# A change to a kernel

A Trainium2 kernel in Tile. Each change is traced through the code before it is run; then its result is given, and at the end why.

## The inputs

From the reference program:

~~~python
D_MODEL = 1024
BATCH = 1
SEQ = 256
DEPTH = 1
CHUNK = 64
N_META = 16
BLOCK = math.gcd(N_META, CHUNK)
N_MIXERS = 2
N_LAYERS_A = (DEPTH + N_MIXERS - 1) // N_MIXERS
N_LAYERS_B = DEPTH // N_MIXERS
EPS = 1e-6
D_FF = 2816
A_HEADS = 8
A_DK = D_MODEL // 2 // A_HEADS
A_DV = D_MODEL // A_HEADS
A_CONV = 4
A_QK = A_HEADS * A_DK
A_V = A_HEADS * A_DV
A_COLS = 2 * A_QK + 2 * A_V + 2 * A_HEADS
B_HEADS = 8
B_DK = 128
B_DV = D_MODEL // B_HEADS
B_F = B_HEADS * B_DK
B_I = B_HEADS * B_DV
B_COLS = 2 * B_F + 2 * B_I
DEPTH_2 = 2
N_A_LAYERS = DEPTH_2 // 2
N_B_LAYERS = DEPTH_2 - N_A_LAYERS
NEG_INF = -1e30
GDN_QK_HEADS = 8
GDN_V_HEADS = 16
GDN_HEAD_DIM = 128
GDN_QK_DIM = GDN_QK_HEADS * GDN_HEAD_DIM
GDN_V_DIM = GDN_V_HEADS * GDN_HEAD_DIM
GDN_CONV_DIM = 2 * GDN_QK_DIM + GDN_V_DIM
GDN_IN_DIM = GDN_CONV_DIM + GDN_V_DIM + 2 * GDN_V_HEADS
GDN_CONV_WIDTH = 4
GDN_CHUNK = 64
SWA_Q_HEADS = 16
SWA_KV_HEADS = 4
SWA_GROUP = SWA_Q_HEADS // SWA_KV_HEADS
SWA_WINDOW = 128
def setup_inputs(seed=0):
    out = dict(first_inputs(seed))
    for name, value in second_inputs(seed + 1).items():
        if name != "x":
            out[name + "_2"] = value
    return out
def setup_inputs(seed=0):
    import zlib
    import numpy as np
    out = dict(_drawn_inputs(seed))
    spreads = {}
    factors = {'a_conv_b': 3.451,
     'a_norm_w_2': 4.205,
     'a_out_norm_w_2': 6.774,
     'kv_norm_w_2': 8.0,
     'b_norm_w_2': 8.0,
     'b_sinks_2': 197.091,
     'ffn_norm_w_2': 4.184,
     'ffn_conv_b_2': 4.063,
     'final_norm_w_2': 22.533,
     'rel_bias_table_2': 3.201}
    for name, (base, spread) in spreads.items():
        noise = np.random.default_rng([zlib.crc32(name.encode()), seed]).standard_normal(out[name].shape)
        drawn = base * np.exp(spread * noise) if base else spread * noise
        out[name] = jnp.asarray(drawn.astype(out[name].dtype))
    for name, factor in factors.items():
        out[name] = (out[name] * factor).astype(out[name].dtype)
    return out
~~~

## The kernel

This version passes the check below. Parts that the changes do not touch are left out, as marked.

~~~python
import math
from contextlib import ExitStack, contextmanager
import numpy as np
import concourse.bass as bass
import concourse.tile as tile
from concourse import mybir
from concourse._compat import with_exitstack
F32 = mybir.dt.float32
F32R = mybir.dt.float32r
I32 = mybir.dt.int32
AF = mybir.ActivationFunctionType
ALU = mybir.AluOpType
AX = mybir.AxisListType
PSUM = bass.MemoryType.PSUM
DRAM = bass.MemoryType.DRAM
D = 1024
KD = 8
NM = 16
SEQ = 256
TT = NM + SEQ
KF = 22
EPS = 1e-6
NEG = -1e30
G_COL = 0
AC_W = 96
AC_B = AC_W + 32
GC_W = AC_B + 8
FC_W = GC_W + 128
FC_B = FC_W + 2 * 132
# ... lines 30 to 37 stand in the diff
K_ML = 256
NKC = 512
class Weave:
    def __init__(self, pe, dve):
        self.pe, self.fill_dve = pe, dve
        self.now = self.dve = self.block = self.pool = 0.0
        self.done, self.fillers, self.chains, self.active, self.delayed = set(), [], [], [], []
        self.free = [0.0] * 8
    def mark(self, *name):
        self.done.add(name)
    def work(self, d, after=0.0):
        self.dve = max(self.dve, self.now + after) + d
        return self.dve
    def later(self, gen, t):
        self.delayed.append([t, gen])
    def gate(self, depth):
        while self.now < self.free[-depth]:
            yield self.free[-depth]
    def step(self):
        while self.fillers:
# ... lines 58 to 63 left out
            if r is None:
                self.now += self.pe
                self.work(self.fill_dve)
# ... lines 67 to 72 left out
    def advance(self, c, pool):
        try:
            cost, lat, d = next(c[1])
            self.now += cost
            c[0] = (self.work(d) if d else self.now) + lat
        except StopIteration:
            pool.remove(c)
    def need(self, name):
        while name not in self.done:
            ready = [c for c in self.delayed if c[0] <= self.now]
            if ready:
                self.advance(ready[0], self.delayed)
            elif not self.step():
                self.now = min([c[0] for c in self.delayed] + [self.block])
    def run(self, conc):
        while self.chains or self.active or self.delayed or self.fillers:
            for c in list(self.chains):
                if len(self.active) < conc and all(d in self.done for d in c[0]):
                    self.active.append([self.now, c[1]])
                    self.chains.remove(c)
            pick = None
            for pool in (self.delayed, self.active):
                for c in pool:
                    if pick is None and c[0] <= self.now:
                        pick = (c, pool)
            if pick is not None:
                self.advance(*pick)
            elif not self.step():
                self.now = min([c[0] for c in self.delayed + self.active] + [self.block])
@with_exitstack
def stack_kernel(ctx, tc, w, xt, cols, rows, gw, baw, rel, kc, kb, out):
    nc = tc.nc
    V, S, P_, T_ = nc.vector, nc.scalar, nc.gpsimd, nc.tensor
    const = ctx.enter_context(tc.tile_pool(name="const", bufs=1))
    wraw = ctx.enter_context(tc.tile_pool(name="wraw", bufs=4))
    wspl = ctx.enter_context(tc.tile_pool(name="wspl", bufs=5))
# ... lines 109 to 111 left out
    pp = ctx.enter_context(tc.tile_pool(name="pp", bufs=1, space=PSUM))
    rot = [0]
    def ps_mm(tag=None):
        if tag is None:
            rot[0] += 1
            tag = "st" if rot[0] % 3 == 0 else "mm"
        return pp.tile([128, 512], F32, name=tag, tag=tag, bufs=2 if tag == "st" else 4)
    def ps_ax():
        return pp.tile([128, 512], F32, name="ax", tag="ax", bufs=2)
    def after(first, then):
        tc.add_manual_dep(then.ins, first.ins.name,
                          mybir.DependencyInfo(mybir.DependencyClass.NoSync, mybir.DependencyReason.DATA),
                          reason="order")
    lastw, lastmm = [None], [None]
# ... lines 126 to 131 stand in the diff
        if raw is None:
# ... lines 133 to 139 stand in the diff
        pool = state["extra"] if in_extra(u) else wspl
        hi = pool.tile([128, 1024], F32R, name="whi", tag="whi")
        lo = pool.tile([128, 1024], F32R, name="wlo", tag="wlo")
# ... lines 143 to 150 stand in the diff
        with tc.tile_pool(name="wx", bufs=3) as pool:
            state["extra"], state["end"] = pool, (first + tiles) // 8
            yield
            state["extra"] = None
    def ahead(cur, want):
        while state["next"] < NH and state["next"] <= want:
            u = state["next"]
            extra = in_extra(u)
            live = [v for v in range(cur, u) if state["half"][v][2] is (state["extra"] if extra else wspl)]
            if u > cur and len(live) >= (3 if extra else 5):
                break
            load_half(u)
            state["next"] += 1
    def wtile(base, i):
        t = base + i
        hf = t // 8
        u = hf
# ... lines 168 to 171 left out
        ahead(hf, u)
        hi, lo, _ = state["half"][hf]
        c = (t % 8) * 128
        return hi[:, c:c + 128], None if lo is None else lo[:, c:c + 128]
# ... lines 176 to 182 left out
    raw0 = wraw.tile([128, 1024], F32, name="raw", tag="raw")
# ... lines 184 to 188 left out
    for u in range(1, 4):
        raws.append(wraw.tile([128, 1024], F32, name="raw", tag="raw"))
# ... lines 191 to 211 left out
    def mm3(ps, wt, x, first, last):
        hi, lo = wt
        xhh, xll = x
        T_.matmul(ps, hi, xhh, start=first, stop=False)
        T_.matmul(ps, hi, xll, start=False, stop=False)
        lastmm[0] = T_.matmul(ps, lo, xhh, start=False, stop=last)
# ... lines 218 to 222 left out
    def proj(base, nm, kt, rhs, T, evac, group=0, mid=None, pss=None):
        m = 0
        if group:
# ... lines 226 to 235 left out
            if mid is not None:
# ... lines 237 to 245 left out
        V.tensor_scalar(out=t.bitcast(I32), in0=v.bitcast(I32), scalar1=1, scalar2=None,
                        op0=ALU.logical_shift_right)
        V.tensor_scalar(out=y.bitcast(I32), in0=t.bitcast(I32), scalar1=-1, scalar2=0x5f3759df,
                        op0=ALU.mult, op1=ALU.add)
# ... lines 250 to 255 left out
    def warm(ps, n, dep=None):
        for _ in range(n):
            ins = T_.matmul(ps[:, 0:128], ones, ones, start=True, stop=True)
            if dep is not None:
                after(dep, ins)
    class Norm:
# ... lines 262 to 266 left out
        def add(self, src, warm=True):
            a = self.acc[:, :self.T]
            if self.pe is not None:
                sq = wk.tile([128, TT], F32, name="sq", tag="sq", bufs=3)
                S.activation(out=sq[:, :self.T], in_=src, func=AF.Square)
# ... lines 272 to 275 left out
            elif self.n == 0:
                S.activation(out=a, in_=src, func=AF.Square)
            else:
                sq = wk.tile([128, TT], F32, name="sq", tag="sq", bufs=3)
                S.activation(out=sq[:, :self.T], in_=src, func=AF.Square)
# ... lines 281 to 288 left out
        def finish(self, half=False, act=True, fill=(0, 0)):
# ... lines 290 to 296 left out
            if pa is None:
                pa = ps_ax()
                for src in (self.acc, self.last):
                    for i, o in enumerate(offs):
                        ins = T_.matmul(pa[:, i:i + 1], src[:, o:o + 128], ones[:, 0:1],
                                        start=src is self.acc and i == 0, stop=src is self.last and i == n - 1)
                if fill[0]:
                    warm(pw, fill[0], ins)
# ... lines 305 to 314 left out
            for i, o in enumerate(offs):
                wd = NM if (T == TT and i == 0) else 128
                ins = T_.transpose(pb[:, o:o + wd], rt[:wd, i:i + 1].to_broadcast([wd, 128]), ident[:wd, :wd])
            if fill[1]:
                warm(pw, fill[1], ins)
# ... lines 320 to 323 left out
    def prep(k, gi, t0):
        hk = h[:, k, t0:]
        S.activation(out=xh[:, k, t0:], in_=hk, func=AF.Identity, scale=gcol(gi, k))
        V.scalar_tensor_tensor(out=xl[:, k, t0:], in0=hk, scalar=gcol(gi, k),
                               in1=xh[:, k, t0:].bitcast(F32), op0=ALU.mult, op1=ALU.subtract)
    def prep_full(k, gi, t0, rb):
# ... lines 330 to 332 left out
        V.scalar_tensor_tensor(out=xn[:, :T], in0=hk, scalar=gcol(gi, k), in1=rb[:, :T],
                               op0=ALU.mult, op1=ALU.mult)
        S.copy(xh[:, k, t0:], xn[:, :T])
        V.tensor_tensor(out=xl[:, k, t0:], in0=xn[:, :T], in1=xh[:, k, t0:].bitcast(F32), op=ALU.subtract)
# ... lines 337 to 341 left out
    def split(dh, dl, src):
        S.copy(dh, src)
        V.tensor_tensor(out=dl, in0=src, in1=dh.bitcast(F32), op=ALU.subtract)
    def down(base, kt, rhs, T, t0, post, fin, group=0, pss=None):
        if post is None:
# ... lines 347 to 365 left out
    def ffn(base, T, t0, rb, conv, post, fin, group=4, gi=None):
        with tc.tile_pool(name="hid", bufs=1) as hp, more_weights(base, 66 * KD):
# ... lines 368 to 370 left out
            def evac(m, ps):
# ... lines 372 to 375 left out
                if conv is None:
# ... lines 377 to 397 left out
            proj(base, 2 * KF, KD, xrhs(t0), T, evac, group=group, mid=None if gi is None else lambda: rescale(gi, t0, rb))
# ... lines 399 to 411 left out
    nc.gpsimd.dma_start(out=rowt, in_=bass.AP(tensor=rows.tensor, offset=rows.offset, ap=[[0, 128], [1, 64]]))
# ... lines 413 to 425 left out
    def lnsig(x, n, pool, dep=None):
        a = pool.tile([128, n], F32, name="lg_a")
        V.scalar_tensor_tensor(out=a, in0=x, scalar=-1.0, in1=x, op0=ALU.mult, op1=ALU.max)
        e = pool.tile([128, n], F32, name="lg_e")
        ins = S.activation(out=e, in_=a, func=AF.Exp, scale=-1.0)
        if dep is not None:
            after(dep, ins)
        V.tensor_scalar(out=a, in0=e, scalar1=2.0, scalar2=None, op0=ALU.add)
        V.reciprocal(a, a)
        y = pool.tile([128, n], F32, name="lg_y")
        V.tensor_tensor(out=y, in0=e, in1=a, op=ALU.mult)
        V.tensor_tensor(out=a, in0=y, in1=y, op=ALU.mult)
        V.tensor_scalar(out=e, in0=a, scalar1=1.0 / 17.0, scalar2=None, op0=ALU.mult)
        for d in (15, 13, 11, 9, 7, 5, 3):
            V.scalar_tensor_tensor(out=e, in0=e, scalar=1.0 / d, in1=a, op0=ALU.add, op1=ALU.mult)
        V.scalar_tensor_tensor(out=e, in0=e, scalar=1.0, in1=y, op0=ALU.add, op1=ALU.mult)
# ... lines 442 to 448 left out
    with tc.tile_pool(name="ml", bufs=1) as mp, tc.tile_pool(name="mw", bufs=2) as mq, more_weights(base, 32 * KD):
# ... lines 450 to 453 left out
        P_.memset(va[:, :, :, 128:130], 1.0)
# ... lines 455 to 492 left out
        V.tensor_tensor(out=gr, in0=psg[:16, :TT], in1=rb[:16, :], op=ALU.mult)
# ... lines 494 to 498 left out
        V.tensor_tensor(out=g_sb, in0=pgt[:, 0:48].rearrange("p (a b) -> p a b", a=3),
                        in1=rowt[:, 0:16].unsqueeze(1).to_broadcast([128, 3, 16]), op=ALU.add)
# ... lines 501 to 505 left out
        V.tensor_scalar(out=fx, in0=fx, scalar1=0.0, scalar2=None, op0=ALU.min)
        V.scalar_tensor_tensor(out=lff, in0=lg, scalar=-2.0, in1=fx, op0=ALU.mult, op1=ALU.add)
# ... lines 508 to 519 left out
        V.scalar_tensor_tensor(out=G_[:16, 0, :], in0=psf[:16, 0:8], scalar=-1.0, in1=g_sb[:16, 0, 0:8],
                               op0=ALU.mult, op1=ALU.add)
        V.scalar_tensor_tensor(out=G_[:, 1:3, :], in0=psf[:, 8:24].rearrange("p (a b) -> p a b", a=2), scalar=-1.0,
                               in1=g_sb[:, 1:3, 0:8], op0=ALU.mult, op1=ALU.add)
# ... lines 524 to 532 left out
        V.tensor_tensor_scan(out=mt, data0=gt, data1=gt, initial=0.0, op0=ALU.max, op1=ALU.max)
# ... lines 534 to 541 left out
        def exp_after(ins):
            after(lastsilu[0], ins)
        def sc(hd):
            p0 = 64 * (hd % 2)
            qh = qk[p0:p0 + 64, hd // 2, :]
            kh = qk[p0:p0 + 64, 4 + hd // 2, :]
            pa = ps_ax()
            for i in range(2):
                T_.transpose(pa[:, i * 128:i * 128 + 128], M_[:, i, hd:hd + 1].to_broadcast([128, 128]), ident)
            T_.matmul(pa[:16, 256:512], kh[:, 0:NM], qh[:, NM:], start=True, stop=True)
            wx = mq.tile([128, 384], F32, name="wx", tag="wx", bufs=3)
            V.scalar_tensor_tensor(out=wx[:, 0:256], in0=pa[:, 0:256], scalar=G_[:, 1, hd:hd + 1],
                                   in1=ml_mask, op0=ALU.subtract, op1=ALU.max)
            V.scalar_tensor_tensor(out=wx[:, 256:384], in0=pa[:, 128:256], scalar=G_[:, 2, hd:hd + 1],
                                   in1=ml_mask[:, 0:128], op0=ALU.subtract, op1=ALU.max)
# ... lines 557 to 602 left out
        V.tensor_tensor(out=em, in0=F_, in1=M_, op=ALU.add)
        exp_after(S.activation(out=em, in_=em, func=AF.Exp, scale=-1.0))
        V.tensor_scalar(out=em, in0=em, scalar1=2.0, scalar2=None, op0=ALU.mult)
        sc(0)
        sc(1)
        for i in range(8):
            num(i)
            if i % 2 == 0 and i < 8:
                ogp(4 + i // 2)
            if i + 2 < 8:
                sc(i + 2)
            if i:
                fin_head(i - 1)
        fin_head(7)
        base += 24 * KD
        down(base, 8, lambda k: (hh[:, k, :], hl[:, k, :]), SEQ, NM, (3, False), fin, group=4)
        base += 8 * KD
# ... lines 620 to 627 stand in the diff
    gx_ = gvp.tile([128, 4096], F32, name="gx", tag="Vn")
    xg = gx_[:, 0:2048].rearrange("p (k t) -> p k t", k=KD)
    u0 = base // 8 + 66
    whole.update({u0: gx_[:, 2048:3072], u0 + 1: gx_[:, 3072:4096], u0 + 2: None, u0 + 3: None})
    def fin(m):
        S.activation(out=xg[:, m, :], in_=h[:, m, NM:], func=AF.Identity, scale=gcol(6, m))
        if m == 0:
            n3.append(Norm(SEQ, True))
        n3[0].add(h[:, m, NM:])
    ffn(base, SEQ, NM, rb, None, (5, True), fin)
    base += 66 * KD
    _, rb = n3[0].finish()
# ... lines 640 to 648 stand in the diff
        pss = ps_mm("mm")
        qT, kT = {}, {}
        def conv4(c, ps, scaled=True):
            if not scaled:
                zr = wk.tile([128, TT], F32, name="zr", tag="sq", bufs=3)[:, :SEQ]
                V.tensor_tensor(out=zr, in0=ps, in1=rb[:, :SEQ], op=ALU.mult)
                ps = zr
            wc = lambda tap: colt[:, GC_W + tap * 32 + c:GC_W + tap * 32 + c + 1]
            y = wk.tile([128, TT], F32, name="gy", tag="fu0", bufs=3)[:, :SEQ]
            S.activation(out=y, in_=ps, func=AF.Copy, scale=wc(3))
            for d in (1, 2, 3):
                V.scalar_tensor_tensor(out=y[:, d:], in0=ps[:, :SEQ - d], scalar=wc(3 - d), in1=y[:, d:],
# ... lines 661 to 667 stand in the diff
                return ps_mm()
            nfill[0] += 1
            return ps_mm("st") if nfill[0] % 3 else ps_ax()
        tanh0 = [None]
        def tanh_silu(dst, y):
            t = wk.tile([128, TT], F32, name="vs", tag="fu1", bufs=2)[:, :SEQ]
            tanh0[0] = S.activation(out=t, in_=y, func=AF.Tanh, scale=0.5)
            V.scalar_tensor_tensor(out=dst, in0=t, scalar=1.0, in1=y, op0=ALU.add, op1=ALU.mult)
        def ev_qk(m, ps):
            y = conv4((m + 8) % 16, ps, m >= 4)
# ... lines 678 to 686 stand in the diff
            yield 0.0, 1.0, 0.0
            for i in range(2):
                T_.matmul(pss[:, i * 16 + m:i * 16 + m + 1], sq[:, i * 128:i * 128 + 128], ones[:, 0:1],
                          start=True, stop=True)
            fill.mark("q", m)
            yield 0.43, 0.0, 0.0
        def qkp(m):
            late = ("g",) in fill.done
            yield from fill.gate(3)
            ps = ps_fill(late)[:, :SEQ]
            b0 = base + pos["kq"[m // 8], m % 8] * KD
            for k in range(KD):
                mm3(ps, wtile(b0, k), xrhs(NM)(k), k == 0, k == KD - 1)
                yield
            ev_qk(m, ps)
        def vp(m):
            late = ("g",) in fill.done
            yield from fill.gate(3)
            ps = ps_fill(late)[:, :SEQ]
            b0 = base + pos["v", m] * KD
            for k in range(KD):
                mm3(ps, wtile(b0, k), xrhs(NM)(k), k == 0, k == KD - 1)
# ... lines 709 to 717 stand in the diff
            pt = ps_ax()
            for i in range(2):
                T_.transpose(pt[:, i * 128:i * 128 + 128], y[:, i * 128:i * 128 + 128], ident)
            for i in range(2):
                S.activation(out=Vn[:, i, m, :], in_=pt[:, i * 128:i * 128 + 128], func=AF.Copy,
                             scale=nkh[:, i, m // 2:m // 2 + 1])
            fill.mark("v", m)
            yield 0.43, 0.0, 0.0
        bar = gp.tile([32, SEQ], F32, name="bar")
        bab = gp.tile([128, 2, 32], F32, name="bab")
        def first():
            pss4 = [ps_mm()[:, :SEQ] for _ in range(4)]
            for k in range(KD):
# ... lines 731 to 740 left out
        def gates():
            yield 0.0, 0.8, 0.0
# ... lines 743 to 746 left out
            yield 0.2, 0.3, 0.2
            fill.mark("b")
        ssk = gp.tile([128, 2, 8], F32, name="ssk")
        nq2 = gp.tile([128, 2, 8], F32, name="nq2")
        nk = gp.tile([128, 2, 8], F32, name="nk")
        nkh = gp.tile([128, 2, 8], F32, name="nkh")
        rk2 = gp.tile([128, 2, 8], F32, name="rk2")
        ax_ = gp.tile([128, 2, 16], F32, name="ax_")
        ea = gp.tile([128, 16], F32, name="ea")
        gg = gp.tile([128, 2, 16], F32, name="gg")
        bt = gp.tile([128, 2, 16], F32, name="bt")
        cc = gp.tile([128, 2, 16], F32, name="cc")
        cn = gp.tile([128, 2, 16], F32, name="cn")
        gc = gp.tile([128, 2, 16], F32, name="gc")
        gx = gp.tile([128, 16], F32, name="gx")
        def norms():
# ... lines 763 to 765 left out
            rk = rsqrt_dve(sskf, 16, gp)
# ... lines 767 to 769 left out
            fill.mark("n")
            yield 0.0, 0.0, 2.4
        def norms_q():
# ... lines 773 to 775 left out
            yield 0.0, 0.0, 0.1
            fill.mark("nq")
        def gates2():
            V.tensor_tensor(out=ax_, in0=bab[:, :, 16:32],
                            in1=rowt[:, 16:32].unsqueeze(1).to_broadcast([128, 2, 16]), op=ALU.add)
            axf = ax_.rearrange("p a b -> p (a b)")
            lg = lnsig(axf, 32, gp)
            V.tensor_scalar(out=axf, in0=axf, scalar1=0.0, scalar2=None, op0=ALU.max)
            V.scalar_tensor_tensor(out=axf, in0=lg, scalar=2.0, in1=axf, op0=ALU.mult, op1=ALU.add)
            after(tanh0[0], S.activation(out=ea, in_=rowt[:, 32:48], func=AF.Exp))
            V.scalar_tensor_tensor(out=gg, in0=ax_, scalar=-1.0, in1=ea.unsqueeze(1).to_broadcast([128, 2, 16]),
                                   op0=ALU.mult, op1=ALU.mult)
            S.activation(out=bt, in_=bab[:, :, 0:16], func=AF.Exp, scale=-1.0)
            btf = bt.rearrange("p a b -> p (a b)")
            V.tensor_scalar(out=btf, in0=btf, scalar1=1.0, scalar2=None, op0=ALU.add)
            V.reciprocal(btf, btf)
            for i in range(2):
                V.tensor_tensor(out=cc[:, i, :].rearrange("p (a b) -> p a b", b=2),
# ... lines 794 to 800 stand in the diff
            T_.matmul(pgc[:, 32:48], ones, gg[:, 0, :], start=True, stop=True)
            V.tensor_copy(gc, pgc[:, 0:32].rearrange("p (a b) -> p a b", a=2))
            V.tensor_tensor(out=gx, in0=pgc[:, 32:48], in1=gc[:, 0, :], op=ALU.subtract)
            yield 0.3, 0.3, 0.2
# ... lines 805 to 812 stand in the diff
            b0 = base + pos["z", m] * KD
            for k in range(KD):
                mm3(ps, wtile(b0, k), xrhs(NM)(k), k == 0, k == KD - 1)
                yield
            t = wk.tile([128, TT], F32, name="zt", tag="fu1", bufs=2)[:, :SEQ]
            S.activation(out=t, in_=ps, func=AF.Tanh, scale=0.5)
# ... lines 819 to 825 stand in the diff
            pk = ps_mm("mm")
            T_.matmul(pk[:, 0:256], kt[:, 0:128], kt, start=True, stop=True)
            T_.matmul(pk[:, 256:384], kt[:, 128:256], kt[:, 128:256], start=True, stop=True)
            pq = ps_mm("mm")
            T_.matmul(pq[:, 0:256], kt[:, 0:128], qt, start=True, stop=True)
            T_.matmul(pq[:, 256:384], kt[:, 128:256], qt[:, 128:256], start=True, stop=True)
            pqm = gq.tile([128, 2, 128], F32, name="pqm", tag="pqm", bufs=1)
            V.tensor_tensor(out=pqm, in0=pq[:, 0:384].rearrange("p (a b) -> p a b", a=3)[:, 0:3:2, :],
                            in1=tri.unsqueeze(1).to_broadcast([128, 2, 128]), op=ALU.mult)
            U, A[q8], N21[q8] = [unit(), unit()], [unit(), unit(), unit()], unit()
            pgs = ps_mm("mm")
            for j in range(2):
                vh = 2 * q8 + j
                pg = pgs[:, j * 256:j * 256 + 256]
                for i in range(2):
                    T_.transpose(pg[:, i * 128:i * 128 + 128], gc[:, i, vh:vh + 1].to_broadcast([128, 128]), ident)
                dc = gq.tile([128, 384], F32, name="dc", tag="dc", bufs=2)
                for i in range(2):
                    S.activation(out=dc[:, i * 256:i * 256 + 128], in_=pg[:, i * 128:i * 128 + 128], func=AF.Relu,
                                 scale=-1.0, bias=gc[:, i, vh:vh + 1])
                S.activation(out=dc[:, 128:256], in_=pg[:, 128:256], func=AF.Exp, bias=gx[:, vh:vh + 1])
                dv = dc.rearrange("p (a b) -> p a b", a=3)[:, 0:3:2, :]
                S.activation(out=dv, in_=dv, func=AF.Exp, scale=-1.0)
                for i in range(2):
# ... lines 850 to 942 stand in the diff
            px = ps_mm("mm")
            for b in (0, 64):
                for g in range(4):
                    T_.matmul(px[b:b + 32, g * 32:g * 32 + 32], r32[b + 32:b + 64, g, :],
                              Y[b + 32:b + 64, g, b + 32:b + 64], start=True, stop=True)
                for g in range(4 if b == 0 else 0):
                    T_.matmul(px[b + 32:b + 64, g * 32:g * 32 + 32], Y[b + 32:b + 64, g, b + 32:b + 64],
                              r32[b + 32:b + 64, g, :], start=True, stop=True)
            for b in (0, 64):
# ... lines 952 to 958 stand in the diff
                T_.matmul(pr[64:128, g * 64:g * 64 + 64], us(g, 0, 64, 64, 64), X[0:64, g, 0:64], start=True, stop=True)
            S.copy(r64[64:128], pr[64:128, 0:256].rearrange("p (g n) -> p g n", g=4))
            yield 0.43, 0.7, 0.0
            px = ps_mm("mm")
# ... lines 963 to 969 stand in the diff
            pcs = [unit(), unit()]
            pc = [pcs[g // 2][:, (g % 2) * 128:(g % 2) * 128 + 128] for g in range(4)]
            fill.need(("v", 2 * q8))
            fill.need(("v", 2 * q8 + 1))
            pw = ps_mm("mm")
            for j in range(2):
                vh = 2 * q8 + j
                T_.matmul(pw[:, j * 128:j * 128 + 128], Y[:, 2 * j], Vn[:, 0, vh, :], start=True, stop=True)
                S.activation(out=pc[2 * j], in_=pw[:, j * 128:j * 128 + 128], func=AF.Copy,
                             scale=cc[:, 0, vh:vh + 1])
            yield 0.43, 1.0, 0.0
            pw2 = ps_mm("mm")
            for j in range(2):
                T_.matmul(pw2[:, j * 128:j * 128 + 128], n21[:, j * 128:j * 128 + 128], pc[2 * j],
# ... lines 984 to 996 stand in the diff
            aa = A.pop(q8)
            po = ps_mm("mm")
            ss = sm.tile([128, 4], F32, name="ss", tag="ss")
            for j in range(2):
                o0 = j * 256
                T_.matmul(po[:, o0:o0 + 128], aa[j][:, 0:128], pc[2 * j], start=True, stop=True)
                T_.matmul(po[:, o0 + 128:o0 + 256], aa[2][:, j * 128:j * 128 + 128], pc[2 * j], start=True, stop=False)
                T_.matmul(po[:, o0 + 128:o0 + 256], aa[j][:, 128:256], pc[2 * j + 1],
                          start=False, stop=True)
            obs = [unit(), unit()]
            ob = [obs[g // 2][:, (g % 2) * 128:(g % 2) * 128 + 128] for g in range(4)]
            for g in range(4):
                S.activation(out=ob[g], in_=po[:, g * 128:g * 128 + 128], func=AF.Square,
                             accum_out=ss[:, g:g + 1])
            rv = sm.tile([128, 4], F32, name="rv", tag="rv")
            V.scalar_tensor_tensor(out=rv.rearrange("p (j i) -> p j i", j=2),
                                   in0=ss.rearrange("p (j i) -> p j i", j=2), scalar=4.0 / 128.0,
                                   in1=nq2[:, :, q8].unsqueeze(1).to_broadcast([128, 2, 2]),
                                   op0=ALU.mult, op1=ALU.add)
# ... lines 1016 to 1022 stand in the diff
            for j in range(2):
                vh = 2 * q8 + j
                fill.need(("z", vh))
                y = gq.tile([128, 256], F32, name="gyo", tag="gyo", bufs=1)
                V.scalar_tensor_tensor(out=y, in0=pt[:, j * 256:j * 256 + 256], scalar=colt[:, WO_C:WO_C + 1],
# ... lines 1028 to 1034 stand in the diff
            while any(("v", m) not in fill.done for m in range(16)):
                yield ("v",)
            acc = [ps_mm("st"), ps_mm("st"), ps_ax(), ps_ax()]
            pss = [acc[j // 2][:, (j % 2) * SEQ:(j % 2) * SEQ + SEQ] for j in range(KD)]
            for k in range(16):
                while ("h", k // 2) not in fill.done:
                    yield ("h", k // 2)
                for j in range(KD):
                    mm3(pss[j], wtile(base_o, KD * k + j), (hhs[k], hls[k]), k == 0 and j % 2 == 0, k == 15 and j % 2 == 1)
                    yield
            for j in range(KD):
                ev_o(j, pss[j])
        def ev_o(m, ps):
            V.tensor_tensor(out=h[:, m, NM:], in0=ps, in1=h[:, m, NM:], op=ALU.add)
# ... lines 1049 to 1066 stand in the diff
    n5 = Norm(SEQ)
    def fin(m):
        prep(m, 7, NM)
        n5.add(h[:, m, NM:])
    bctx = ctx.enter_context(ExitStack())
    bp = bctx.enter_context(tc.tile_pool(name="bias", bufs=1))
    relt = bp.tile([32, 16], F32, name="relt")
    kbt = bp.tile([33, 384], F32, name="kbt")
    msk = bp.tile([16, 384], F32, name="msk")
    bv = bp.tile([16, 384], F32, name="bv")
    Tb = bp.tile([128, 16, 256], F32, name="Tb")
    bvd = gdr.tile([16, 16, 384], F32, name="bvd")
    def bias_in():
        nc.gpsimd.dma_start(out=relt, in_=rel)
        nc.gpsimd.dma_start(out=kbt, in_=kb)
        nc.gpsimd.dma_start(out=msk, in_=bass.AP(tensor=kb.tensor, offset=kb.offset + 32 * 384, ap=[[0, 16], [1, 384]]))
    def bias_rows():
        pb = ps_ax()
        T_.matmul(pb[:16, 0:384], relt, kbt[:32, :], start=True, stop=True)
        V.tensor_tensor(out=bv, in0=pb[:16, 0:384], in1=msk, op=ALU.add)
        nc.gpsimd.dma_start(out=bvd.rearrange("q h x -> h q x"), in_=bv.unsqueeze(1).to_broadcast([16, 16, 384]))
    pace = bp.tile([128, 16], F32, name="pace")
    def bias_tile(a):
        P_.tensor_copy(pace[:, a:a + 1], newest[0].bitcast(F32))
        nc.gpsimd.dma_start(out=Tb[8 * a:8 * a + 8], in_=bass.AP(
            tensor=bvd.tensor, offset=bvd.offset + (a % 2) * 8 * (16 * 384 - 1) + 127 - 16 * (a // 2), ap=[[16 * 384 - 1, 8], [384, 16], [1, 256]]))
# ... lines 1093 to 1095 left out
    ffn(base, SEQ, NM, rb, 0, None, fin, gi=9)
# ... lines 1097 to 1102 left out
    with more_weights(base, 20 * KD), tc.tile_pool(name="at", bufs=1) as ap_, tc.tile_pool(name="aw", bufs=2) as aq:
        kk = ap_.tile([128, 2, SEQ], F32, name="kk")
        vt = ap_.tile([128, 2, 256], F32, name="vt")
        hh = ap_.tile([128, 8, SEQ], F32R, name="ahh")
        hl = ap_.tile([128, 8, SEQ], F32R, name="ahl")
        def ev_kv(m, ps):
            if m < 2:
                V.tensor_tensor(out=kk[:, m, :], in0=ps, in1=rb[:, :SEQ], op=ALU.mult)
            else:
# ... lines 1112 to 1116 left out
                for i in range(2):
                    S.activation(out=vt[:, i, (m - 2) * 128:(m - 2) * 128 + 128], in_=pt[:, i * 128:i * 128 + 128],
                                 func=AF.Copy, scale=rt[:, i:i + 1])
        proj(base, 4, KD, xrhs(NM), SEQ, ev_kv, group=4)
# ... lines 1121 to 1129 left out
        def hq_of(m, hf):
            return (m if m < 4 else m + 4) + 4 * hf
        def sco(m):
# ... lines 1133 to 1136 left out
            for hf in range(2):
                hq = h0 + 4 * hf
                p0 = 64 * hf
                kh = kk[p0:p0 + 64, hq // 8, :]
                qh = qt[p0:p0 + 64, :]
# ... lines 1142 to 1149 left out
                V.reduce_max(out=mx[:, hf, 0:1], in_=s[:, 0:128], axis=AX.X)
                V.reduce_max(out=mx[:, hf, 1:2], in_=s[:, 128:384], axis=AX.X)
                ss.append(s)
# ... lines 1153 to 1155 left out
            for hf in range(2):
                hq = h0 + 4 * hf
                sk = rowt[:, 48 + hq:49 + hq]
                s = ss[hf]
                V.tensor_scalar(out=nm[:, hf, :], in0=mx[:, hf, :], scalar1=sk, scalar2=-1.0,
                                op0=ALU.max, op1=ALU.mult)
                S.activation(out=s[:, 0:128], in_=s[:, 0:128], func=AF.Exp, bias=nm[:, hf, 0:1],
                             accum_out=dn[:, hf, 0:1])
                S.activation(out=s[:, 128:384], in_=s[:, 128:384], func=AF.Exp, bias=nm[:, hf, 1:2],
                             accum_out=dn[:, hf, 1:2])
                S.activation(out=es[:, hf, :], in_=nm[:, hf, :], func=AF.Exp, bias=sk)
# ... lines 1167 to 1169 left out
        def pv(m):
            ss, dn = pts.pop(m)
            pTs = []
            for hf in range(2):
                pt = ps_ax()
                for i in range(3):
                    T_.transpose(pt[:, i * 128:i * 128 + 128], ss[hf][:, i * 128:i * 128 + 128], ident)
                pT = aq.tile([128, 384], F32, name="pT", tag="pT", bufs=3)
                S.copy(pT, pt[:, 0:384])
                pTs.append(pT)
            po = ps_mm("mm" if m >= 6 else None)
            for hf in range(2):
                kv = hq_of(m, hf) // 4
                v0 = vt[:, 0, kv * 64:kv * 64 + 64]
                v1 = vt[:, 1, kv * 64:kv * 64 + 64]
                pT = pTs[hf]
                o0 = hf * 64
# ... lines 1187 to 1189 left out
            on = aq.tile([128, 256], F32, name="on", tag="on", bufs=2)
            V.tensor_tensor(out=on.rearrange("p (n f d) -> p n f d", n=2, f=2),
                            in0=po[:, 0:256].rearrange("p (n f d) -> p n f d", n=2, f=2),
                            in1=dn.rearrange("p f n -> p n f").unsqueeze(3).to_broadcast([128, 2, 2, 64]),
# ... lines 1194 to 1198 left out
            V.tensor_tensor(out=hl[:, m, :], in0=px[:, 0:256], in1=hh[:, m, :].bitcast(F32), op=ALU.subtract)
# ... lines 1200 to 1237 left out
def layout(inputs):
# ... lines 1239 to 1251 left out
    parts += [_tiles(gi[:, :6144], [dict(k=8, q=0, v=16, z=32)[kind] + m for kind, m in GD_ORDER], 4),
# ... lines 1253 to 1255 left out
    wq = f("b_w_q_2")[0].reshape(D, 16, 64)[:, hp].reshape(D, D)
    wo2 = f("b_w_o_2")[0].reshape(16, 64, D)[hp].reshape(D, D)
    parts += [_tiles(f("w_kv_2"), [0, 1, 2, 3], 4), _tiles(wq, d8), _tiles(wo2, d8, 4)]
# ... lines 1259 to 1292 left out
def kernel(**inputs):
# ... lines 1294 to 1298 left out
    for n, a in arrs.items():
        arrays[f"in_{n}"] = a
        args[n] = nc.dram_tensor(f"in_{n}", a.shape, mybir.dt.from_np(a.dtype), kind="ExternalInput").ap()
    out = nc.dram_tensor("out_t", (128, 8, SEQ), F32, kind="ExternalOutput").ap()
# ... lines 1303 to 1308 left out
~~~

## The check

Each version is built for the chip and then run in the instruction-level simulator with its race detector on. The run must end, and the outputs must be finite and agree with the reference within bounds. A version can fail by a data race, a semaphore race, a deadlock, NaN or inf, wrong values, a read of memory that it has not written, or a refusal by the build. The simulator fills memory that was never written with NaN and refuses most reads of bytes that still belong to an earlier tile. Tile gives a tile its slot at its first write; tiles of one tag take their slots in the order in which the code first writes them, while other ready work may be reordered; a deadlock over slots is found when the kernel is built.

## Change 1, to the kernel above

~~~diff
--- before.py
+++ after.py
@@ -30,8 +30,8 @@
 WO_C = FC_B + 88
 NCOL = WO_C + 1
 LOOK = 3
-INVERT_COST = 55.0
-GD_ORDER = [(kind, m) for kind, a, b in (("k", 0, 8), ("q", 0, 4), ("z", 0, 8), ("q", 4, 8), ("z", 8, 16), ("v", 0, 16))
+INVERT_COST = 54.0
+GD_ORDER = [(kind, m) for kind, a, b in (("k", 0, 8), ("q", 0, 8), ("z", 0, 16), ("v", 0, 16))
             for m in range(a, b)]
 K_ID = 0
 K_TRI = 128
@@ -126,6 +126,7 @@
     state = {"next": 0, "half": {}, "extra": None, "end": 0}
     NH = 2 * w.shape[0]
     whole = {}
+    wq, share = [nc.sync], [False]
     def in_extra(u):
         return state["extra"] is not None and u < state["end"] and u % 8 in (1, 4, 7)
     def load_half(u, raw=None):
@@ -133,7 +134,7 @@
             raw = whole.get(u)
             if raw is None:
                 raw = wraw.tile([128, 1024], F32, name="raw", tag="raw")
-            lastw[0] = nc.sync.dma_start(out=raw, in_=w[u // 2, :, (u % 2) * 1024:(u % 2) * 1024 + 1024])
+            lastw[0] = wq[0].dma_start(out=raw, in_=w[u // 2, :, (u % 2) * 1024:(u % 2) * 1024 + 1024])
         if u in whole:
             state["half"][u] = (raw, None, None)
             return
@@ -143,8 +144,8 @@
         for c in ((0, 512), (512, 1024)):
             S.copy(hi[:, c[0]:c[1]], raw[:, c[0]:c[1]])
         for c in ((0, 512), (512, 1024)) if u == 0 else ((0, 1024),):
-            V.tensor_tensor(out=lo[:, c[0]:c[1]], in0=raw[:, c[0]:c[1]], in1=hi[:, c[0]:c[1]].bitcast(F32),
-                            op=ALU.subtract)
+            (P_ if share[0] and u % 2 else V).tensor_tensor(out=lo[:, c[0]:c[1]], in0=raw[:, c[0]:c[1]],
+                                                            in1=hi[:, c[0]:c[1]].bitcast(F32), op=ALU.subtract)
         state["half"][u] = (hi, lo, pool)
     @contextmanager
     def more_weights(first, tiles):
@@ -620,8 +621,8 @@
     _, rb = n2.finish()
     gdr = ctx.enter_context(tc.tile_pool(name="gdr", bufs=1, space=DRAM))
     UG = 4 * 129 * 32
-    ud = [gdr.tile([16, UG], F32, name=f"ud{i}") for i in range(2)]
-    xyd = [gdr.tile([64, 32, 64], F32, name=f"xyd{i}") for i in range(2)]
+    ud = gdr.tile([32, UG], F32, name="ud")
+    xyd = gdr.tile([128, 32, 64], F32, name="xyd")
     n3 = []
     gv = ctx.enter_context(ExitStack())
     gvp = gv.enter_context(tc.tile_pool(name="gv", bufs=1))
@@ -640,9 +641,9 @@
     n4 = Norm(SEQ)
     with tc.tile_pool(name="gd", bufs=1) as gp, tc.tile_pool(name="gw", bufs=2) as gq:
         def unit():
-            return gp.tile([128, SEQ], F32, name="u1k", tag="u1k", bufs=55)
+            return gp.tile([128, SEQ], F32, name="u1k", tag="u1k", bufs=67)
         def unit_r():
-            return gp.tile([128, SEQ], F32R, name="u1k", tag="u1k", bufs=55)
+            return gp.tile([128, SEQ], F32R, name="u1k", tag="u1k", bufs=67)
         Vn = gvp.tile([128, 2, 16, 128], F32, name="Vn", tag="Vn")
         bat = unit()
         nc.gpsimd.dma_start(out=bat, in_=baw.rearrange("p a b -> p (a b)"))
@@ -661,7 +662,7 @@
                                        op0=ALU.mult, op1=ALU.add)
             return y
         pos = {km: i for i, km in enumerate(GD_ORDER)}
-        fill = Weave(pe=0.32, dve=0.14)
+        fill = Weave(pe=0.355, dve=0.08)
         nfill = [0]
         def ps_fill(late):
             if not late:
@@ -678,9 +679,9 @@
             dst = unit()
             (kT if m < 8 else qT)[m % 8] = dst
             tanh_silu(dst, y)
-            t = fill.work(1.2 if m >= 4 else 1.55)
+            t = fill.work(1.43 if m >= 4 else 1.85)
             fill.free.append(t)
-            fill.later(sumsq(m, dst), fill.work(0.34, t + 0.6 - fill.now) + 0.3)
+            fill.later(sumsq(m, dst), fill.work(0.47, t + 0.6 - fill.now) + 0.3)
         def sumsq(m, src):
             sq = wk.tile([128, TT], F32, name="sq", tag="sq", bufs=3)
             S.activation(out=sq[:, :SEQ], in_=src, func=AF.Square)
@@ -709,9 +710,9 @@
                 yield
             y = conv4(16 + m, ps)
             tanh_silu(y, y)
-            t = fill.work(1.2)
+            t = fill.work(1.43)
             fill.free.append(t)
-            fill.later(vt(m, y), fill.work(0.34, t + 0.6 - fill.now) + 0.3)
+            fill.later(vt(m, y), fill.work(0.47, t + 0.6 - fill.now) + 0.3)
         def vt(m, y):
             while ("n",) not in fill.done:
                 yield 0.0, 0.5, 0.0
@@ -794,7 +795,7 @@
                                 in0=bt[:, i, :].rearrange("p (a b) -> p a b", b=2),
                                 in1=rk2[:, i, :].unsqueeze(2).to_broadcast([128, 8, 2]), op=ALU.mult)
             V.tensor_scalar(out=cn, in0=cc, scalar1=-1.0, scalar2=None, op0=ALU.mult)
-            yield 0.0, 1.5, 3.6
+            yield 0.0, 1.5, 5.0
             pgc = ps_ax()
             for i in range(2):
                 T_.matmul(pgc[:, i * 16:i * 16 + 16], tri, gg[:, i, :], start=True, stop=True)
@@ -805,8 +806,7 @@
             fill.mark("g")
         N21, A, zs, hhs, hls = {}, {}, {}, {}, {}
         def urows(g):
-            t = ud[g // 16]
-            return bass.AP(tensor=t.tensor, offset=t.offset + (g % 16) * UG, ap=[[128, 128], [UG, 2], [1, 128]])
+            return bass.AP(tensor=ud.tensor, offset=ud.offset + g * UG, ap=[[128, 128], [UG, 2], [1, 128]])
         def zp(m):
             yield from fill.gate(3)
             ps = ps_fill(True)[:, :SEQ]
@@ -819,7 +819,7 @@
             z = unit()
             V.scalar_tensor_tensor(out=z, in0=t, scalar=1.0, in1=ps, op0=ALU.add, op1=ALU.mult)
             zs[m] = z
-            fill.free.append(fill.work(0.34, 0.7))
+            fill.free.append(fill.work(0.42, 0.7))
             fill.mark("z", m)
         def stage1(q8):
             kt, qt = kT.pop(q8), qT.pop(q8)
@@ -850,93 +850,77 @@
                     V.scalar_tensor_tensor(out=U[j][:, i * 128:i * 128 + 128], in0=pk[:, i * 256:i * 256 + 128],
                                            scalar=cn[:, i, vh:vh + 1], in1=dc[:, i * 256:i * 256 + 128],
                                            op0=ALU.mult, op1=ALU.mult)
-                t = fill.work(0.8)
-                fill.later(ustore(q8, j, U[j]), t + 0.5)
+                nc.sync.dma_start(out=urows(4 * q8 + 2 * j), in_=U[j])
                 V.tensor_tensor(out=N21[q8][:, j * 128:j * 128 + 128], in0=pk[:, 128:256], in1=dc[:, 128:256],
                                 op=ALU.mult)
                 V.tensor_tensor(out=A[q8][2][:, j * 128:j * 128 + 128], in0=pq[:, 128:256], in1=dc[:, 128:256],
                                 op=ALU.mult)
                 V.tensor_tensor(out=A[q8][j].rearrange("p (a b) -> p a b", a=2), in0=pqm, in1=dv, op=ALU.mult)
-                fill.work(1.1)
+                fill.work(1.9)
                 yield 0.86, 0.3, 0.0
-        stored = [0]
-        def ustore(q8, j, u):
-            (nc.gpsimd if q8 < 4 else nc.scalar).dma_start(out=urows(4 * q8 + 2 * j), in_=u)
-            stored[0] += 1
-            if stored[0] % 8 == 0:
-                fill.mark("s", stored[0] // 8 - 1)
-            yield 0.0, 0.0, 0.0
-        def front(hf):
-            for q8 in range(4 * hf, 4 * hf + 4):
+        def front():
+            for q8 in range(8):
                 while ("q", 8 + q8) not in fill.done:
                     yield 0.0, 0.5, 0.0
                 yield from stage1(q8)
-            fill.mark("f", hf)
+                if q8 % 4 == 3:
+                    pr = slice(16 * q8 - 48, 16 * q8 + 16)
+                    nc.sync.dma_start(out=B[pr], in_=bass.AP(tensor=ud.tensor, offset=ud.offset + pr.start * 129 * 32,
+                                                             ap=[[129 * 32, 64], [128, 32], [1, 32]]))
+            fill.mark("s")
         B = gp.tile([128, 32, 32], F32, name="B", tag="B")
         Z = gp.tile([128, 32, 32, 2], F32, name="Z", tag="Z")
         P_.memset(Z, 0.0)
         P_.memset(Z.rearrange("p a b t -> p (a b t)")[:, 0:2048:66], 1.0)
         tmp = gp.tile([128, 256], F32, name="tmp")
-        lastinv = [None]
-        xyt = [gp.tile([128, 4, 256], F32, name=f"XY{i}") for i in range(3)]
-        for t in xyt:
-            P_.memset(t, 0.0)
-        def invert(hf):
-            p0 = 64 * hf
-            pr = slice(p0, p0 + 64)
-            X, Y = Z[pr, :, :, 0], Z[pr, :, :, 1]
-            nc.gpsimd.dma_start(out=B[pr], in_=bass.AP(tensor=ud[hf].tensor, offset=ud[hf].offset,
-                                                     ap=[[129 * 32, 64], [128, 32], [1, 32]]))
-            first = None
+        xyt = []
+        def invert():
+            X, Y = Z[:, :, :, 0], Z[:, :, :, 1]
+            share[0] = False
+            fill.fill_dve = 0.16
             for i in range(31):
                 n = 31 - i
-                t = tmp[pr, 0:n * (i + 1)].rearrange("p (r j) -> p r j", r=n)
-                ins = P_.tensor_tensor(out=t, in0=X[:, i, 0:i + 1].unsqueeze(1).to_broadcast([64, n, i + 1]),
-                                 in1=B[pr, i, i + 1:32].unsqueeze(2).to_broadcast([64, n, i + 1]), op=ALU.mult)
-                if first is None and lastinv[0] is not None:
-                    after(lastinv[0], ins)
-                first = ins
+                t = tmp[:, 0:n * (i + 1)].rearrange("p (r j) -> p r j", r=n)
+                P_.tensor_tensor(out=t, in0=X[:, i, 0:i + 1].unsqueeze(1).to_broadcast([128, n, i + 1]),
+                                 in1=B[:, i, i + 1:32].unsqueeze(2).to_broadcast([128, n, i + 1]), op=ALU.mult)
                 P_.tensor_tensor(out=X[:, i + 1:32, 0:i + 1], in0=X[:, i + 1:32, 0:i + 1], in1=t, op=ALU.add)
-            lastinv[0] = P_.tensor_copy(Y, X.rearrange("p i j -> p j i"))
-            nc.gpsimd.dma_start(out=xyd[hf], in_=Z[pr].rearrange("p a b t -> p a (b t)"))
-            fill.pool = max(fill.pool, fill.now + 6.0) + INVERT_COST
-            yield 0.0, fill.pool + 6.0 - fill.now, 0.0
-            fill.mark("i", hf)
-        turn = [0.0]
+            P_.tensor_copy(Y, X.rearrange("p i j -> p j i"))
+            for hf in range(2):
+                pr = slice(64 * hf, 64 * hf + 64)
+                nc.gpsimd.dma_start(out=xyd[pr], in_=Z[pr].rearrange("p a b t -> p a (b t)"))
+            xyt.append(gp.tile([128, 4, 256], F32, name="XYB", tag="B"))
+            P_.memset(xyt[0], 0.0)
+            XZ = gp.tile([128, 2, 4, 256], F32, name="XZ", tag="Z")
+            for i in range(2):
+                P_.memset(XZ[:, i], 0.0)
+                xyt.append(XZ[:, i])
+            fill.pool = max(fill.now, fill.dve) + 9.0 + INVERT_COST
+            yield 0.0, fill.pool + 3.0 - fill.now, 0.0
+            fill.mark("i")
+            share[0] = True
+            fill.fill_dve = 0.08
+            fill.sp = fill.now
         def levels(q8):
             u = [unit(), unit()]
             for j in range(2):
                 nc.sync.dma_start(out=u[j], in_=urows(4 * q8 + 2 * j))
-            t = max(fill.now, turn[0])
-            turn[0] = t + 5.0
-            yield 0.0, t - fill.now, 0.0
-            if q8 < 6:
-                XY = xyt[q8 % 3]
-            elif q8 == 6:
-                XY = gp.tile([128, 4, 256], F32, name="XY", tag="B")
-                P_.memset(XY, 0.0)
-            else:
-                XY = gp.tile([128, 2048], F32, name="XY", tag="Z")[:, 0:1024].rearrange("p (g c) -> p g c", g=4)
-                P_.memset(XY, 0.0)
-            src = xyd[q8 // 4]
+            XY = xyt[q8 % 3]
             for a in range(4):
-                ins = nc.sync.dma_start(out=XY[32 * a:32 * a + 32, :, 64 * a:64 * a + 64], in_=bass.AP(
-                    tensor=src.tensor, offset=src.offset + (16 * (q8 % 4) + a) * 2048,
+                nc.sync.dma_start(out=XY[32 * a:32 * a + 32, :, 64 * a:64 * a + 64], in_=bass.AP(
+                    tensor=xyd.tensor, offset=xyd.offset + (16 * q8 + a) * 2048,
                     ap=[[64, 32], [4 * 2048, 4], [1, 64]]))
-                after(lastw[0], ins)
+            fill.sp = max(fill.sp, fill.now) + 2.8
             xyv = XY.rearrange("p g (c t) -> p g c t", t=2)
             X, Y = xyv[:, :, :, 0], xyv[:, :, :, 1]
-            yield 0.0, 3.0, 0.0
+            yield 0.0, fill.sp + 2.0 - fill.now, 0.0
             def us(g, r0, nr, c0, ncl):
                 return u[g // 2][r0:r0 + nr, (g % 2) * 128 + c0:(g % 2) * 128 + c0 + ncl]
             r32 = unit()[:, 0:128].rearrange("p (g n) -> p g n", g=4)
             pr = ps_mm("mm")
             for b in (0, 64):
                 for g in range(4):
-                    ins = T_.matmul(pr[b + 32:b + 64, g * 32:g * 32 + 32], us(g, b, 32, b + 32, 32), X[b:b + 32, g, b:b + 32],
-                                    start=True, stop=True)
-                    if b == 0 and g == 0:
-                        after(lastmm[0], ins)
+                    T_.matmul(pr[b + 32:b + 64, g * 32:g * 32 + 32], us(g, b, 32, b + 32, 32), X[b:b + 32, g, b:b + 32],
+                              start=True, stop=True)
             for b in (32, 96):
                 S.copy(r32[b:b + 32], pr[b:b + 32, 0:128].rearrange("p (g n) -> p g n", g=4))
             yield 0.5, 0.9, 0.0
@@ -952,7 +936,7 @@
                 V.tensor_copy(Y[b:b + 32, :, b + 32:b + 64], px[b:b + 32, 0:128].rearrange("p (g n) -> p g n", g=4))
                 if b == 0:
                     V.tensor_copy(X[32:64, :, 0:32], px[32:64, 0:128].rearrange("p (g n) -> p g n", g=4))
-            yield 1.0, 0.4, 0.8
+            yield 1.0, 0.4, 0.9
             r64 = unit().rearrange("p (g n) -> p g n", g=4)
             pr = ps_mm("mm")
             for g in range(4):
@@ -963,7 +947,7 @@
             for g in range(4):
                 T_.matmul(px[0:64, g * 64:g * 64 + 64], r64[64:128, g, :], Y[64:128, g, 64:128], start=True, stop=True)
             V.tensor_copy(Y[0:64, :, 64:128], px[0:64, 0:256].rearrange("p (g n) -> p g n", g=4))
-            yield 0.43, 0.4, 0.3
+            yield 0.43, 0.4, 0.42
             yield from solve(q8, Y)
         def solve(q8, Y):
             n21 = N21.pop(q8)
@@ -984,13 +968,14 @@
                           start=True, stop=True)
             V.tensor_tensor(out=Vn[:, 1, 2 * q8:2 * q8 + 2, :], in0=Vn[:, 1, 2 * q8:2 * q8 + 2, :],
                             in1=pw2[:, 0:256].rearrange("p (a b) -> p a b", a=2), op=ALU.subtract)
-            yield 0.43, 0.4, 0.34
+            yield 0.43, 0.4, 0.42
             pw3 = ps_mm("mm")
             for j in range(2):
                 vh = 2 * q8 + j
                 T_.matmul(pw3[:, j * 128:j * 128 + 128], Y[:, 2 * j + 1], Vn[:, 1, vh, :], start=True, stop=True)
                 S.activation(out=pc[2 * j + 1], in_=pw3[:, j * 128:j * 128 + 128], func=AF.Copy,
                              scale=cc[:, 1, vh:vh + 1])
+            fill.mark("y", q8)
             yield 0.43, 1.0, 0.0
             yield from outp(q8, pc)
         def outp(q8, pc):
@@ -1016,7 +1001,7 @@
             ro = rsqrt_dve(rv, 4, sm)
             for g in range(4):
                 S.activation(out=ob[g], in_=po[:, g * 128:g * 128 + 128], func=AF.Copy, scale=ro[:, g:g + 1])
-            yield 1.28, 2.7, 1.2
+            yield 1.34, 2.7, 2.6
             pt = ps_mm("mm")
             for g in range(4):
                 T_.transpose(pt[:, g * 128:g * 128 + 128], ob[g], ident)
@@ -1028,7 +1013,7 @@
                                        in1=zs.pop(vh), op0=ALU.mult, op1=ALU.mult)
                 hhs[vh], hls[vh] = unit_r(), unit_r()
                 split(hhs[vh], hls[vh], y)
-            yield 0.85, 0.8, 1.5
+            yield 0.45, 0.8, 1.8
             fill.mark("h", q8)
         base_o = base + 48 * KD
         def op_all():
@@ -1049,18 +1034,19 @@
             prep(m, 9, NM)
             n4.add(h[:, m, NM:])
         first()
+        wq[0], share[0] = nc.scalar, True
         gen = {"k": qkp, "q": lambda m: qkp(8 + m), "v": vp, "z": zp}
         fill.fillers = [gen[kind](m) for kind, m in GD_ORDER[4:]] + [op_all()]
         fill.chains = [([("q", 4)], gates()), ([("q", m) for m in range(8)], norms()),
                        ([("q", m) for m in range(8, 16)], norms_q()), ([("n",), ("b",)], gates2()),
-                       ([("g",)], front(0)), ([("s", 0)], invert(0)), ([("f", 0)], front(1)),
-                       ([("s", 1), ("s", 0)], invert(1))]
+                       ([("g",)], front()), ([("s",)], invert())]
         for q8 in range(8):
-            cond = [("i", q8 // 4)]
-            if 3 <= q8 < 6:
-                cond.append(("h", q8 - 3))
+            cond = [("i",)]
+            if q8 >= 3:
+                cond.append(("y", q8 - 3))
             fill.chains.append((cond, levels(q8)))
         fill.run(6)
+        wq[0], share[0] = nc.sync, False
         base += 64 * KD
     gv.close()
     _, rb = n4.finish()
~~~

### Trace

1. Hunks in order.
   - `GD_ORDER` puts all q tiles before z; `INVERT_COST` changes.
   - `wq`/`share`: weight DMAs may go to another queue (tag `raw`), and `lo` may be computed on `P_` for odd u.
   - `ud`, `xyd` become one DRAM tile each.
   - Tag `u1k` goes from 55 to 67 slots.
   - Weave costs change.
   - `urows` uses one base.
   - U stores move to `nc.sync` inside `stage1`.
   - `front()` and `invert()` cover all eight q8. Tags `B` and `Z` are reused for the three XY buffers.
   - `levels` drops its order hints and uses `xyt[q8 % 3]`. Mark `("y", q8)` is added.
   - The chain list changes, and `wq`/`share` are restored after the run.

2. Weight order. `pos` and `layout` both enumerate `GD_ORDER`: k 8 + q 8 + z 16 + v 16 = 48 entries, as before. `_tiles(gi[:, :6144], [... for kind, m in GD_ORDER], 4)` packs in the same order as `b0 = base + pos[...] * KD` reads. The first four entries are still k0..k3, which `fill.fillers` skips with `GD_ORDER[4:]`. `ahead` only moves forward and the fillers run in the same order, so the weights agree.

3. SBUF space. Removed: `XY0..XY2`, each 4*256*4 = 4096 bytes per partition, 12288 in all. Added: 12 slots of 256*4 = 1024, also 12288. Tag `B`: `B` is 32*32*4 = 4096 and `XYB` is 4*256*4 = 4096. Tag `Z`: `Z` is 32*32*2*4 = 8192 and `XZ` is 2*4*256*4 = 8192, while the old `XY` there was 2048*4 = 8192. Growth is exactly 0.

4. Can a weight DMA on `nc.scalar` deadlock ACT? It waits for one of four `raw` slots. A slot is released by earlier `S.copy` calls and by the earlier `lo` subtraction on V or `P_`, or, for the two `whole` units given as `None`, by the earlier matmuls of `first()`. All of these are traced before the DMA, and the Pool ones before the inversion do not depend on it. While the inversion is outstanding `share[0] = False`, so no `lo` queues behind it until the mark. Even a late one would only wait, since the inversion needs nothing traced after it. The DMA skill page makes ACT a legal HWDGE issuer, and the transfer casts nothing.

5. Is the `P_` subtraction legal? `raw`, `hi` and `lo` are all SBUF tiles, so the rule that GpSimd cannot touch PSUM is not met. Inputs are viewed as F32; the output is F32R, as on V. The Trainium skill does not say whether GpSimd handles an F32R output differently. The bytes are 4-byte floats, and both writers compute the same fp32 difference. This remains a small open risk.

6. DRAM addresses. `UG` = 4*129*32 = 16512. The highest store has g = 4*7+2 = 30. Its last element is 30*16512 + 16512 + 127*128 + 127 = 528255, below 32*16512 = 528384.
   B load at q8 = 3: `pr` = 0..64, offset 0. At q8 = 7: `pr` = 64..128, offset 64*4128 = 264192 = 16*UG. Within one g, partition b begins at b*4128 = (32b)*128 + 32b, the diagonal block. Its last element is 3*4128 + 31*128 + 31 = 16383, the last element a U store writes. Every byte read was written.

7. Are stores and loads ordered? `urows` stores, B loads and the later `u[j]` loads are all on `nc.sync`, and queue order is not completion order by the DMA skill page. `ud` is a pool tile named through `ud.tensor`, so Tile traces the read after write and generates the waits. The first B load is traced after the q8 = 0..3 stores, the second after q8 = 4..7, and every `levels` load after `("i",)`. The removed `("s", hf)` marks are replaced by `("s",)`, set after the last B load. No printed chain still names `("f", 0)` or `("i", 0)`.

8. `invert` by hand. X is [128,32,32]. i = 0: n = 31, t = `tmp[:, 0:31]`. i = 15: n = 16, 16*16 = 256 columns, exactly `tmp`. i = 30: n = 1, 31 columns. The broadcasts say 128 and the operands have 128 partitions. Each instruction stays on its own partitions, so no Q7 core reads another's. Identity and zeros come from the two earlier memsets of Z.

9. Reuse of `B` and `Z`. `B` is last read at i = 30, before `P_.memset(xyt[0], 0.0)`. `Z` is last read by the two `xyd` stores; the XZ memsets are traced after them and wait for the release through DMA completion. The stores do not depend on the memsets, so there is no cycle. After that neither `B` nor the X/Y views of Z are used. All 8 KiB of XZ are cleared by `for i in range(2)`, so no NaN stays off the diagonal.

10. XY rotation. q8 = 0,1,2 use 0,1,2; q8 = 3 uses 0, q8 = 6 uses 0, q8 = 7 uses 1. Does q8 = 3 overwrite `Y` still wanted by q8 = 0? The last read of Y is the `pw3` matmul. `fill.mark("y", q8)` follows it, and the condition is `("y", q8 - 3)`. For q8 = 7 it is `("y", 4)`. Tile orders the write after the read.
    Is stale content harmful? The DMA rewrites the diagonal 32-blocks. `Y[b:b+32, :, b+32:b+64]`, `X[32:64, :, 0:32]` and `Y[0:64, :, 64:128]` are written before they are read. Lower Y blocks are never written and stay zero, as the solve needs.
    `xyd` read offset: (16*7+3)*2048 plus 3*4*2048 reaches row 127 of 128.

11. `fill.sp` is not set in `__init__`. It is set in the resumption that marks `("i",)`, before the generator ends and before `run` can start any `levels`. It is defined when read.

12. Slots of `u1k`. After `front`: A 3*8 + N21 8 = 32, plus zs 16 = 48. At stage1 of q8 = 7: 7*4 + kt, qt 2 + U 2 + 4 + 16 = 52, plus U tiles in flight, whose stores complete on their own. v tiles use `wk` and `Vn`.
    In `levels` a q8 adds at most 3 (u 2 + r32, then u 2 + r64). At most three q8 are before their `y`, so +9. One past `y` stands at pcs 2 - N21 1 = +1, +3 inside the step that creates obs, and -2 after it. Three of those give at most +5, so about 62 of 67. A finished q8 removes A 3, N21 1, z 2 and adds four hhs/hls, net -2, even if `op_all` has not consumed them. No slot cycle.

13. PSUM. `stage1` holds `pk`, `pq`, `pgs`, with the long-lived `pss` also in `mm`: four slots. A `qkp` begun before `("g",)` may hold another `mm`, but its remaining matmuls are ready work and need none of the three, so they can run first. Fillers begun after `g` use `st`/`ax`. `op_all` takes all of `st` and `ax` only after every v mark; `levels`, `solve` and `outp` take `mm`. The removed `after(lastmm[0], ins)` and `after(lastw[0], ins)` were NoSync ordering hints, carrying no data.

14. Weave progress. `invert` yields one finite delay, and `need` for v and z steps fillers that come before `op_all`. The line that sets `self.block` is left out; nothing printed makes a named mark unreachable.

15. Weighing. No certain fault was found. The riskiest new access is the refill of `xyt[q8 % 3]` in the memory of old B and Z. It is closed by `cond.append(("y", q8 - 3))` and by the full memsets after the last Z store. Remaining doubt is the F32R output on `P_` and scheduling of slots in unseen lines. The forecast is that the version passes.

Verdict before the run: it passes the check (chance of passing: 84 in 100).

### Result

The version passed the check.

## Why change 1 passed

A near version deadlocked:

~~~text
DeadlockException: Deadlock detected!
Tile u1k_9054 (needed by I-9056, InstDMACopy from kernel.py::904) is waiting for a slot of tag 'u1k' (without tag= or offset=, a tile's tag is its name) of pool 'gd' (bufs=55); all of that tag's slots are held by u1k_7539, u1k_7540, u1k_7541, u1k_7542, u1k_7585, u1k_7586, u1k_7587, u1k_7588, u1k_7633, u1k_7634, u1k_7635, u1k_7636, u1k_7684, u1k_7685, u1k_7686, u1k_7687, u1k_7749, u1k_7750, u1k_7751, u1k_7752, u1k_7796, u1k_7797, u1k_7798, u1k_7799, u1k_7843, u1k_7844, u1k_7845, u1k_7846, u1k_7882, u1k_7918, u1k_7963, u1k_7964, u1k_7965, u1k_7966, u1k_8000, u1k_8104, u1k_8140, u1k_8176, u1k_821 [cut]
[cut]
~~~

From that version to this one (the hunks that bear on the fault; 3 others are left out):

~~~diff
--- before.py
+++ after.py
@@ -642,7 +642,7 @@
     with tc.tile_pool(name="gd", bufs=1) as gp, tc.tile_pool(name="gw", bufs=2) as gq:
         def unit():
-            return gp.tile([128, SEQ], F32, name="u1k", tag="u1k", bufs=55)
+            return gp.tile([128, SEQ], F32, name="u1k", tag="u1k", bufs=67)
         def unit_r():
-            return gp.tile([128, SEQ], F32R, name="u1k", tag="u1k", bufs=55)
+            return gp.tile([128, SEQ], F32R, name="u1k", tag="u1k", bufs=67)
         Vn = gvp.tile([128, 2, 16, 128], F32, name="Vn", tag="Vn")
         bat = unit()
@@ -979,4 +976,5 @@
                 S.activation(out=pc[2 * j + 1], in_=pw3[:, j * 128:j * 128 + 128], func=AF.Copy,
                              scale=cc[:, 1, vh:vh + 1])
+            fill.mark("y", q8)
             yield 0.43, 1.0, 0.0
             yield from outp(q8, pc)
@@ -1045,6 +1043,6 @@
         for q8 in range(8):
             cond = [("i",)]
-            if q8 >= 6:
-                cond.append(("h", q8 - 6))
+            if q8 >= 3:
+                cond.append(("y", q8 - 3))
             fill.chains.append((cond, levels(q8)))
         fill.run(6)
~~~

The riskiest place was tag `u1k`. `front()` now runs all eight `stage1` calls before any `levels`, so A 3*8 + N21 8 + `zs` up to 16 = 48 slots can be live.

The near version had `bufs=55` and gated only `q8 >= 6`, so with `fill.run(6)` six `levels` could start. Two `u` tiles each make 48 + 12 = 60. Its message names a DMA copy waiting for a `u1k` slot, likely the `u[j]` load. The holders printed include eight groups of four consecutive ids, which fit A, A, A, N21 per q8; several later single ids are likely z tiles. Slots are given in first-write order, so the later tiles that would let a q8 finish queue behind that load.

This version has `bufs=67` and `cond.append(("y", q8 - 3))`. At most three q8 are before their `y` (+9) and three are past it (+5), 62 in all. The 12 KiB come from dropping the separate `XY` tiles and reusing tags `B` and `Z`. By this bound the gate alone is not shown to fit 55, since 48 + 9 = 57 (not run). The same gate protects `xyt[q8 % 3]`, because `pw3` is the last reader of `Y`.

The deciding rule, slots at first write in code order, comes from the check's text; the slot shortage is in the message.

On a chip. No chip run of this version is shown, and a pass in the simulator leaves that open.

The trace in hindsight. The forecast was right. Step 12 decided it: 24 + 8 + 16 = 48, then 9 and 5 give 62 of 67, which recounts correctly. Step 3 (12288 bytes out and in), step 6 (528255 below 528384) and step 10 (last reader `pw3`) also hold. Step 13's "its remaining matmuls are ready work" is a guess about scheduling, and steps 13 and 14 lean on left-out lines, such as the last read of `pss`. The pass settles the doubt of step 5, the F32R output on `P_`, for the build and simulator only.

To carry over. When a change runs all producers before any consumer, add up the live tiles of the shared tag at that point plus those of every chain the gates let start, and compare the sum with `bufs`.
